# A change to a kernel

A Trainium2 kernel in Tile. Each change is traced through the code before it is run; then its result is given, and at the end why.

## The inputs

From the reference program:

~~~python
D_MODEL = 1024
BATCH = 1
SEQ = 1024
DEPTH = 1
HEAD_DIM = 64
N_ATTN_HEADS = 8
N_KV_GROUPS = 2
HEADS_PER_GROUP = N_ATTN_HEADS // N_KV_GROUPS
ATTN_WIDTH = N_ATTN_HEADS * HEAD_DIM
CONV_WIDTH = D_MODEL - ATTN_WIDTH
KV_WIDTH = N_KV_GROUPS * HEAD_DIM
N_BRANCH = 3
CMP_BLOCK = 32
CMP_STRIDE = 16
CMP_HIDDEN = 4 * HEAD_DIM
SEL_BLOCK = 64
SEL_TOPK = 16
WINDOW = 512
Q_BLOCK = 128
CONV_K = 3
D_FF = 4 * D_MODEL
IN_WIDTH = ATTN_WIDTH + 6 * KV_WIDTH + N_BRANCH * N_ATTN_HEADS + 3 * CONV_WIDTH
EPS = 1e-6
NEG = -1e30
FORCE_BONUS = 1e4
kernel_name = "nsa_shortconv_hymba_trunk"
_drawn_inputs = setup_inputs
def setup_inputs(seed: int = 0) -> dict:
    key = jax.random.key(seed)
    ks = jax.random.split(key, 16)
    f32 = jnp.float32
    def nrm(k, shape, scale):
        return jax.random.normal(k, shape, f32) * scale
    return {
        'x': nrm(ks[0], (BATCH, SEQ, D_MODEL), 1.0),
        'g_mix_norm': 1.0 + nrm(ks[1], (DEPTH, D_MODEL), 0.02),
        'w_in': nrm(ks[2], (DEPTH, D_MODEL, IN_WIDTH), D_MODEL ** -0.5),
        'g_q': 1.0 + nrm(ks[3], (DEPTH, HEAD_DIM), 0.02),
        'g_k': 1.0 + nrm(ks[4], (DEPTH, N_BRANCH, HEAD_DIM), 0.02),
        'pe_cmp': nrm(ks[5], (DEPTH, 2, CMP_BLOCK, HEAD_DIM), 0.1),
        'w_cmp1': nrm(ks[6], (DEPTH, 2, CMP_BLOCK * HEAD_DIM, CMP_HIDDEN), (CMP_BLOCK * HEAD_DIM) ** -0.5),
        'b_cmp1': nrm(ks[7], (DEPTH, 2, CMP_HIDDEN), 0.01),
        'w_cmp2': nrm(ks[8], (DEPTH, 2, CMP_HIDDEN, HEAD_DIM), CMP_HIDDEN ** -0.5),
        'b_cmp2': nrm(ks[9], (DEPTH, 2, HEAD_DIM), 0.01),
        'conv_w': nrm(ks[10], (DEPTH, CONV_K, CONV_WIDTH), CONV_K ** -0.5),
        'g_out': 1.0 + nrm(ks[11], (DEPTH, D_MODEL), 0.02),
        'w_o': nrm(ks[12], (DEPTH, D_MODEL, D_MODEL), (2 * DEPTH * D_MODEL) ** -0.5),
        'g_ffn_norm': 1.0 + nrm(ks[13], (DEPTH, D_MODEL), 0.02),
        'w_up': nrm(ks[14], (DEPTH, D_MODEL, D_FF), D_MODEL ** -0.5),
        'w_down': nrm(ks[15], (DEPTH, D_FF, D_MODEL), (2 * DEPTH * D_FF) ** -0.5),
    }
def setup_inputs(seed=0):
    import zlib
    import numpy as np
    out = dict(_drawn_inputs(seed))
    spreads = {}
    factors = {'g_mix_norm': 2.831,
     'g_q': 8.0,
     'g_k': 8.0,
     'b_cmp1': 8.0,
     'b_cmp2': 8.0,
     'g_out': 4.544,
     'g_ffn_norm': 4.103}
    for name, (base, spread) in spreads.items():
        noise = np.random.default_rng([zlib.crc32(name.encode()), seed]).standard_normal(out[name].shape)
        drawn = base * np.exp(spread * noise) if base else spread * noise
        out[name] = __import__('jax').numpy.asarray(drawn.astype(out[name].dtype))
    for name, factor in factors.items():
        out[name] = (out[name] * factor).astype(out[name].dtype)
    return out
~~~

## The kernel

This version passes the check below. Parts that the changes do not touch are left out, as marked.

~~~python
import heapq
from contextlib import ExitStack
import numpy as np
import concourse.bass as bass
import concourse.tile as tile
from concourse import mybir
from concourse._compat import with_exitstack
F32 = mybir.dt.float32
F32R = mybir.dt.float32r
BF16 = mybir.dt.bfloat16
AF = mybir.ActivationFunctionType
ALU = mybir.AluOpType
AX = mybir.AxisListType
PSUM = bass.MemoryType.PSUM
DRAM = bass.MemoryType.DRAM
P = 128
T = 1024
D = 1024
NT = T // P
KD = D // P
H = 8
G = 2
R = H // G
HD = 64
AW = H * HD
CW = D - AW
# ... lines 27 to 32 left out
QUADS = ((0, 1, 2, 3), (4, 5, 6, 7))
# ... lines 34 to 39 left out
C_KV = AW
C_GATE = AW + 6 * G * HD
C_CONV = C_GATE + 3 * H
# ... lines 43 to 59 left out
    left, right = (side(s) for s in pattern.split("->"))
# ... lines 61 to 77 left out
    def rearrange(self, pattern, **sizes):
        split, order, merged = axes(pattern, self.shadow.shape, sizes)
        s = self.shadow.reshape(split).transpose(order).view()
        s.shape = merged
        return self.step(s, lambda a: a.rearrange(pattern, **sizes))
    def bitcast(self, dt):
        return self.step(self.shadow, lambda a: a.bitcast(dt))
    def unsqueeze(self, k):
        return self.step(np.expand_dims(self.shadow, k), lambda a: a.unsqueeze(k))
    def to_broadcast(self, shape):
        return self.step(np.broadcast_to(self.shadow, shape), lambda a: a.to_broadcast(shape))
# ... lines 89 to 114 left out
        self.base, self.bases, self.raw, self.port, self.plus = None, [], set(), False, 0.0
# ... lines 116 to 123 left out
class Plan:
# ... lines 125 to 144 left out
    def pool(self, **kw):
        outer = self
        class Pool:
            def __enter__(self):
                self.bases, self.real, self.bufs = [], None, kw.get("bufs", 1)
                self.name, self.dram = kw["name"], kw.get("space") == DRAM
                self.psum = kw.get("space") == PSUM
                self.node = outer.pool_node(self.enter)
                return self
            def enter(self):
                self.real_pool = outer.tc.tile_pool(**kw)
                self.real = self.real_pool.__enter__()
            def __exit__(self, *a):
                if outer.done:
                    self.real_pool.__exit__(None, None, None)
                else:
                    n = outer.pool_node(lambda: self.real_pool.__exit__(None, None, None))
                    for b in self.bases:
                        n.preds.update(x.k for x in b.nodes + [b.node])
                    self.bases = None
            def tile(self, shape, dtype, name, tag=None, bufs=None):
                k = dict(name=name)
                if tag is not None:
                    k["tag"] = tag
                if bufs is not None:
                    k["bufs"] = bufs
                b = Base(self, shape, dtype, k)
                ring = outer.rings.setdefault((id(self), tag or name), [bufs or self.bufs])
                b.ring, b.node = ring, outer.node(None, [self.node])
                b.node.base = b
                if len(ring) > 1:
                    b.node.preds.add(ring[-1].node.k)
                ring.append(b)
                outer.bases.append(b)
                self.bases.append(b)
                def make():
                    b.tile = self.real.tile(shape, dtype, **k)
                b.node.do.append(make)
                return View(b, b.shadow, ())
        return Pool()
# ... lines 185 to 190 left out
    def op(self, name, engine, method, a, kw):
        views = [("" if i else "out", v) for i, v in enumerate(a)] + list(kw.items())
        views = [(k, v) for k, v in views if isinstance(v, View)]
        preds, raw, touched = set(), set(), []
# ... lines 195 to 241 left out
    follow = ()
# ... lines 243 to 290 left out
    def schedule(self, weight=lambda n: -.03 * n.k, rings=True):
# ... lines 292 to 341 left out
        while True:
# ... lines 343 to 358 left out
            for e in names:
                if ready[e]:
                    t = free[e]
                elif wait[e]:
# ... lines 363 to 441 left out
def trunk_layer(ctx, tc, x, g_mix_norm, w_in, g_q, g_k, pe_cmp, w_cmp1, b_cmp1, w_cmp2, b_cmp2,
                conv_w, g_out, w_o, g_ffn_norm, w_up, w_down, out):
    plan = Plan(tc)
# ... lines 445 to 449 left out
    conv_w, w_o, w_up, w_down = conv_w[0], w_o[0], w_up[0], w_down[0]
    def pool(stack, name, bufs=1, side=None, space=None):
        kw = {}
        if side is not None:
            kw["side"] = side
        if space is not None:
            kw["space"] = space
        return stack.enter_context(plan.pool(name=name, bufs=bufs, reuse_waits="tile", **kw))
    def tt(eng, o, a, b, op):
        eng.tensor_tensor(o, a, b, op=op)
    def copy_act(o, i, scale=1.0):
        nc.scalar.activation(o, i, AF.Copy, scale=scale)
# ... lines 462 to 464 left out
    def mm3(ps, ah, al, bh, bl, first, last, **kw):
        nc.tensor.matmul(ps, ah, bh, start=first, stop=False, **kw)
        nc.tensor.matmul(ps, ah, bl, start=False, stop=False, **kw)
        nc.tensor.matmul(ps, al, bh, start=False, stop=last, **kw)
    def dup(ap):
        return ap.unsqueeze(1).to_broadcast([P, 2, HD])
    cst = pool(ctx, "cst")
    st = pool(ctx, "st", bufs=3)
    ident = cst.tile([P, P], F32, name="ident")
    nc.gpsimd.memset(ident, 0.0)
    nc.gpsimd.affine_select(out=ident, in_=ident, pattern=[[-1, P]], compare_op=ALU.not_equal, fill=1.0, base=0,
                            channel_multiplier=1)
    mhalf = cst.tile([P, H], F32, name="mhalf")
# ... lines 478 to 481 left out
    nc.scalar.activation(warm, ones, AF.Exp)
    cols = cst.tile([P, 68], F32, name="cols")
    gates = cst.tile([P, NT, G, 3, R], F32, name="gates")
    rconv = cst.tile([P, NT], F32, name="rconv")
    rffn = cst.tile([P, NT], F32, name="rffn")
    qscale = cst.tile([P, H], F32, name="qscale")
    for h in range(H):
        nc.gpsimd.memset(qscale[:, h:h + 1], 0.125 * 2.0 ** (h + 1))
    G_MIX, G_FFN, G_OUT, CONV0, PE0 = 0, 8, 16, 24, 36
    def rsqrt(o, ss, n, scale):
        t = st.tile([P, n], F32, name="rs_t", tag=f"rs{n}")
        nc.vector.tensor_scalar(t, ss, scale, EPS, op0=ALU.mult, op1=ALU.add)
        nc.gpsimd.tensor_tensor(o, t, mhalf[:, :n], op=ALU.pow)
    yacc = {}
    dram = pool(ctx, "dram", space=DRAM)
    kv_d = dram.tile([T, 2 * G * HD], F32, name="kv_d")
# ... lines 498 to 524 stand in the diff
        if alloc is None:
            raw = wp.tile(shape, F32, name="w_raw", bufs=2)
            hi, lo = wp.tile(shape, F32R, name="w_hi"), wp.tile(shape, F32R, name="w_lo")
        else:
            raw, hi, lo = alloc(shape)
        nc.sync.dma_start(raw, src)
        if gcol is None:
            copy_act(hi, raw)
            tt(lo_eng or nc.gpsimd, lo, raw, hi.bitcast(F32), ALU.subtract)
        else:
            for j in range(shape[1]):
                c = cols[:, gcol + j:gcol + j + 1]
                copy_act(hi[:, j], raw[:, j], scale=c)
                nc.vector.scalar_tensor_tensor(lo[:, j], raw[:, j], c, hi[:, j].bitcast(F32),
                                               op0=ALU.mult, op1=ALU.subtract)
        return hi, lo
    wiv = w_in.rearrange("(k p) n -> p k n", p=P)
    def w_chunk(c0, n, lo_eng=None):
        return [w_piece(wiv[:, 2 * j:2 * j + 2, c0:c0 + n], [P, 2, n], gcol=G_MIX + 2 * j)
                for j in range(4)]
    with ExitStack() as a:
        xp = pool(a, "xp", bufs=2, side="right")
        xts = [xp.tile([P, D], F32, name="xt", tag="xt", bufs=8) for _ in range(NT)]
        plan.plus = 100.0
        nc.sync.dma_start(xts[0], x2d[0:P])
        plan.plus = 50.0
# ... lines 551 to 556 left out
        plan.plus = 0.0
        tp = psB.tile([P, 512], F32, name="tp", tag="tr", bufs=3)
        nc.tensor.transpose(tp[:, :68], rows, ident[:68, :68])
        nc.vector.tensor_copy(cols, tp[:, :68])
        def norm_in(tb):
            xt = xts[tb]
            junk = xp.tile([P, D], BF16, name="junk", tag="junk", bufs=1)
            ss = st.tile([P, 1], F32, name="ss")
            nc.scalar.activation(junk, xt, AF.Square, accum_out=ss)
            ri = st.tile([P, 1], F32, name="ri")
            rsqrt(ri, ss, 1, 1.0 / D)
            nc.vector.tensor_scalar(xt, xt, ri, None, op0=ALU.mult)
            for half in range(2):
                tp = psB.tile([P, 4, P], F32, name="tp", tag="tr", bufs=3)
                for j in range(4):
                    k = half * 4 + j
                    nc.tensor.transpose(tp[:, j], xt[:, k * P:(k + 1) * P], ident)
                d = (slice(None), slice(half * 4, half * 4 + 4), slice((tb % 4) * P, (tb % 4 + 1) * P))
                split_psum(hTh[tb // 4][d], hTl[tb // 4][d], tp)
        nc.sync.dma_start(xts[1], x2d[P:2 * P])
        norm_in(0)
        kv_pieces = w_chunk(C_KV, 512)
        for tb in range(2, NT):
            last = nc.sync.dma_start(xts[tb], x2d[tb * P:(tb + 1) * P])
            if tb == 5:
                plan.follow = (last,)
# ... lines 583 to 588 stand in the diff
        pss = [psB.tile([P, 512], F32, name="zp", tag="mm") for _ in tbs]
        for j, (wh, wl) in enumerate(pieces):
            for ps, tb in zip(pss, tbs):
                t = slice((tb % 4) * P, (tb % 4 + 1) * P)
                for i in range(2):
                    k = 2 * j + i
                    mm3(ps[:, :n], hTh[tb // 4][:, k, t], hTl[tb // 4][:, k, t], wh[:, i], wl[:, i],
                        k == 0, k == KD - 1)
# ... lines 597 to 605 stand in the diff
            nc.vector.tensor_reduce(ss, sq.rearrange("p (g d) -> p g d", g=G), axis=AX.X, op=ALU.add)
            ri = st.tile([P, G], F32, name="kri")
            rsqrt(ri, ss, G, 1.0 / HD)
            for g in range(G):
# ... lines 610 to 630 stand in the diff
        plan.follow = ()
        def compress_steps():
            for kv in range(2):
                yield
                ch = cp.tile([P, 16, HD], F32, name="ch")
                for g in range(G):
                    c0 = kv * G * HD + g * HD
                    nc.sync.dma_start(ch[g * 64:(g + 1) * 64],
                                      kv_d[:, c0:c0 + HD].rearrange("(i p) d -> i p d", p=16))
                A = {}
                for half in range(2):
                    A[half] = (cp.tile([P, 8, P], F32R, name=f"ah{half}"), cp.tile([P, 8, P], F32R, name=f"al{half}"))
                for q4 in range(2):
                    yield
                    tp = psB.tile([P, 4, P], F32, name="tp", tag="tr", bufs=3)
                    for j in range(4):
# ... lines 647 to 653 stand in the diff
                        ah, al = A[half]
                        n = P - half
                        d = slice(q4 * 4, q4 * 4 + 4)
                        copy_act(ah[:, d, :n], raw[:, :, half:])
                        tt(nc.gpsimd, al[:, d, :n], raw[:, :, half:], ah[:, d, :n].bitcast(F32), ALU.subtract)
                for half in range(2):
                    if half:
                        for a_ in A[half]:
# ... lines 662 to 677 stand in the diff
                nc.scalar.activation(th, th, AF.Tanh, scale=GELU_C)
                nc.vector.tensor_scalar(hx, hx, 0.5, None, op0=ALU.mult)
                nc.vector.scalar_tensor_tensor(hx, th, 1.0, hx, op0=ALU.add, op1=ALU.mult)
                yield
# ... lines 682 to 699 stand in the diff
                    rsqrt(ri, ss, 1, 1.0 / HD)
                    nc.vector.scalar_tensor_tensor(kcn.rearrange("p (a d) -> p a d", a=2), dup(kc), ri,
                                                   dup(gk_bc[:, 0]), op0=ALU.mult, op1=ALU.mult)
                else:
                    for g in range(G):
                        cps = psB.tile([P, 512], F32, name="cps", tag="mm")
# ... lines 706 to 730 stand in the diff
            nc.scalar.activation(sq, z, AF.Square)
            ss = st.tile([P, H], F32, name="qss")
            nc.vector.tensor_reduce(ss, sq.rearrange("p (h d) -> p h d", h=H), axis=AX.X, op=ALU.add)
            ri = st.tile([P, H], F32, name="qri")
# ... lines 735 to 803 stand in the diff
        KH = [kp.tile([P, KW], F32R, name=f"KH{g}") for g in range(G)]
        KL = kp.tile([P, KW], F32R, name="KL")
        half = [slice(g * HD, (g + 1) * HD) for g in range(G)]
        def split_keys(g, c0, n, ps):
            copy_act(KH[g][:, c0:c0 + n], ps)
            tt(nc.vector, KL[half[g], c0:c0 + n], ps[half[g]], KH[g][half[g], c0:c0 + n].bitcast(F32), ALU.subtract)
        d_sw = kp.tile([P, 1152], F32, name="d_sw")
        d_c = kp.tile([P, 120], F32, name="d_c")
        d_edge = d_sw[:, 512:640]
        for d_, n, step, base in ((d_sw[:, 0:512], 512, 1, -896), (d_sw[:, 512:1152], 640, 1, -512), (d_c, 120, 16, -865)):
            nc.gpsimd.iota(d_, pattern=[[step, n]], base=base, channel_multiplier=-1,
                           allow_small_or_imprecise_dtypes=True)
            nc.gpsimd.affine_select(d_, d_, pattern=[[-step, n]], compare_op=ALU.is_ge, fill=-1e30,
                                    base=-base, channel_multiplier=1)
        nc.gpsimd.affine_select(d_edge, d_edge, pattern=[[1, P]], compare_op=ALU.is_gt, fill=-1e30,
                                base=0, channel_multiplier=-1)
# ... lines 820 to 826 stand in the diff
            split_keys(g, 0, NCMP, tpk[:, 0, g * 64:(g + 1) * 64])
        psB_stack.close()
        cps_stack, psP_stack = ctx.enter_context(ExitStack()), ctx.enter_context(ExitStack())
        psP = pool(psP_stack, "psP", bufs=3, space=PSUM, side="right")
        psC = pool(cps_stack, "psC", space=PSUM, side="right")
        psS_stack = ExitStack()
        psS = pool(psS_stack, "psS", bufs=2, space=PSUM)
        q_load = []
        def scores(tb, g, Qt, filler):
            Qg, Qz = Qt
            W = (tb + 1) * P
            WW = min(W, 640)
            nm = st.tile([P, 3, R], F32, name="nm")
            sm = st.tile([P, 3, R], F32, name="sm")
            pc = pts[g].tile([P, R, NCMP], F32, name="pc", bufs=1)
            Ps = []
            k_w = NCMP + T + W - WW
            N = NCMP + W
            cuts = [N] if N <= 512 else [320, N] if N <= 640 else [N - 512, N] if N <= 1024 else [320, N - 512, N]
            pieces = []
            c0 = 0
            for c1 in cuts:
                parts = [] if c0 else [(0, 0, NCMP, 0)]
                o = max(c0, NCMP)
                parts.append((1, o - NCMP, c1 - o, o - c0))
                pieces.append((c0, c1 - c0, parts))
                c0 = c1
            if WW == 640:
                pieces.append((k_w + 384, 256, [(2, 384, 256, 0)]))
                pieces.append((k_w, 384, [(2, 0, 384, 0)]))
# ... lines 857 to 871 left out
            for sl, r in enumerate(HEADS):
# ... lines 873 to 876 left out
                dst = {0: pc[:, r], 2: pt[:, 0:WW], 1: pt[:, 640:640 + W]}
                seen = set()
                for _, group in banks:
# ... lines 880 to 883 left out
                    for k, m, s0, parts in group:
                        for b, off, n, x in parts:
# ... lines 886 to 889 left out
                            nc.vector.tensor_tensor_reduce(out=dst[b][:, off:off + n], in0=s_[:, s0 + x:s0 + x + n],
                                                           in1=dd[:, d0 + off:d0 + off + n],
                                                           scale=sc, scalar=acc if b in seen else 1e20,
                                                           op0=ALU.add, op1=ALU.min, accum_out=acc)
                            seen.add(b)
                for b in (1, 2):
                    nc.scalar.activation(dst[b], dst[b], AF.Exp, bias=nm[:, b, sl:sl + 1],
                                         scale=-1.0, accum_out=sm[:, b, sl:sl + 1])
# ... lines 898 to 911 left out
            for sl, r in enumerate(HEADS):
                o = dst_w[sl]
                tt(nc.gpsimd, o, o, rr[:, 2, sl:sl + 1].to_broadcast([P, WW]), ALU.mult)
            c = rr[:, 0].rearrange(order, j=2).unsqueeze(3).to_broadcast([P, 2, 2, NCMP])
            tt(nc.gpsimd, pv, pv, c, ALU.mult)
            return (Ps, pc), ra
        def queries(tb):
            Qs = []
            for g in range(G):
                qx = kp.tile([P, R, 2, HD], F32, name="qx", bufs=1)
                q_load.append(nc.sync.dma_start(qx.rearrange("p h a d -> p (h a d)"),
                                                q_d[tb * P:(tb + 1) * P, g * 512:(g + 1) * 512]))
                tp = psP.tile([P, 4, P], F32, name="tpq", tag="pt")
                for r in range(R):
                    nc.tensor.transpose(tp[:, r], qx[:, r].rearrange("p a d -> p (a d)"), ident)
                Qg = kp.tile([P, R, P], F32R, name="Qg", bufs=3)
                Qz = kp.tile([P, R, P], F32R, name="Qz", bufs=2)
                copy_act(Qg, tp)
                nc.gpsimd.memset(Qz[half[1 - g]].bitcast(F32), 0.0)
                nc.gpsimd.tensor_copy(Qz[half[g]], Qg[half[g]])
                Qs.append((Qg, Qz))
            return Qs
        ssc = psS.tile([P, 512], F32, name="s_")[:, :NT]
        plan.plus = -10.0
        for tb in range(NT):
            nc.tensor.matmul(ssc[:, tb:tb + 1], sqs[tb // 4][:, (tb % 4) * P:(tb % 4 + 1) * P], ones,
                             start=True, stop=True)
        plan.plus = 0.0
        rsqrt(rconv, ssc, NT, 1.0 / CW)
# ... lines 941 to 948 stand in the diff
        for it, tb in [*enumerate(ORDER)][6:] + [*enumerate(ORDER)][:6]:
            xt = xq.tile([P, D], F32, name="xt") if it >= 6 else y_tile([P, D], f"y{tb}")
            nc.sync.dma_start(xt, x2d[tb * P:(tb + 1) * P])
            t = slice(tb * P, (tb + 1) * P)
            for nh in range(2):
                n = slice(nh * 512, (nh + 1) * 512)
                tag, bufs = (("ot", 2), ("ot", 2), ("ms", 1))[(it * 2 + nh) % 3]
# ... lines 956 to 962 stand in the diff
                yacc[tb] = xt
            else:
                nc.gpsimd.dma_start(x1_d[tb * P:(tb + 1) * P], xt)
            for i in range(2):
                if kts:
                    k_transposes(*kts.pop(0))
            if it == 3:
                Qn = queries(ORDER[0])
                first = scores(ORDER[0], 0, Qn[0], [])
    b_stack.close()
    e1 = pool(ctx, "e1", side="right")
    with ExitStack() as c_:
        wo_p = pool(c_, "wo_p", bufs=4, side="right")
        pp_ = pool(c_, "pp_", bufs=2, side="right")
        c2 = c_.enter_context(ExitStack())
        pq = pool(c2, "pq", bufs=2, side="right")
        pts.append(pool(c2, "pt1", side="right"))
        wo_pc = []
        VC.append(pq.tile([P, G, P], F32R, name="vco", bufs=1))
        nc.gpsimd.memset(VC[1][:64].bitcast(F32), 0.0)
        copy_act(VC[1][64:], VC[0][:64].bitcast(F32))
        def load_wo():
            for c in range(4):
                wo_pc.append(w_piece(wov[:, c:c + 1], [P, 1, D], gcol=G_OUT + c,
                                     alloc=lambda sh: (e1.tile(sh, F32, name="w_raw", tag="x"), wo_p.tile(sh, F32R, name="w_hi"), wo_p.tile(sh, F32R, name="w_lo"))))
        def weigh(tb, g, probs, rr, osb):
            Ps, pc = probs
            nw = min(tb + 1, 5)
            steps = []
            og = osb[:, g * 256:(g + 1) * 256].rearrange("p (i j d) -> p j i d", i=2, j=2)
            def load(ins):
                n = len(ins)
                tp = psP.tile([P, 4, P], F32, name="tp", tag="pt")[:, :n]
# ... lines 996 to 1023 left out
            def drain(n):
                while len(fifo) > n:
                    ot, first, last, hl, v = fifo.pop(0)
# ... lines 1027 to 1029 left out
            def block(ot, first, last, ins, v):
                hl = load(ins)
# ... lines 1032 to 1041 left out
            steps.append(lambda: drain(0))
# ... lines 1043 to 1045 left out
        def finish(tb, osb):
# ... lines 1047 to 1049 left out
            ri = st.tile([P, 1], F32, name="ri")
            rsqrt(ri, ss, 1, 1.0 / AW)
            tp = psC.tile([P, 4, P], F32, name="tpo", tag="ms", bufs=1)
# ... lines 1053 to 1057 left out
            for nh in range(2):
# ... lines 1059 to 1061 left out
                for c in range(4):
                    wh, wl = wo_pc[c]
# ... lines 1064 to 1082 left out
        for it, tb in enumerate(order):
# ... lines 1084 to 1117 left out
            hop[name] = [pl_.tile([P, 4, 512], F32R, name=f"{name}{q}") for q in "hl"]
        def turn(name, tb, row):
            tp = bank_e("tp").rearrange("p (a b) -> p a b", a=4)
# ... lines 1121 to 1141 left out
        def up_raw(q):
            raw = (ex.tile([P, KD, 2 * P], F32, name="wu", tag="x") if q % 3 == 0 else
                   vp.tile([P, KD, 2 * P], F32, name="wu", tag=("vs", "vw")[q % 3 - 1]))
# ... lines 1145 to 1150 left out
        def split(pair, raw, eng):
            hi, lo = pair
# ... lines 1153 to 1157 left out
        UP = {"A11": ("B11", "X"), "A12": ("B21", "W"), "S2": ("T2", "X"), "S1": ("T1", "Z"), "S3": ("T3", "X"),
# ... lines 1159 to 1161 left out
        def product(A, ps, name):
            wh, wl = [k4(a) for a in w_unit()]
            split((wh, wl), A[name], LO[name])
            b, chain = UP[name]
# ... lines 1166 to 1168 left out
            bh, bl = hop[b]
            for k in range(4):
                mm3(ps[chain], wh[:, k], wl[:, k], bh[:, k], bl[:, k], start and k == 0, k == 3,
                    skip_group_check=True)
# ... lines 1173 to 1187 left out
        for tb in late[:-1]:
            differences(tb)
        for tb in late[:-1]:
# ... lines 1191 to 1206 left out
        for tb in late[:-1]:
            turn("B22", tb, rows[tb][1])
            turn("T4", tb, rows[mate(tb)][1])
        tb = late[-1]
# ... lines 1211 to 1296 left out
    def down_raw(q):
        raw = (vp.tile([P, 2, D], F32, name="wd", tag=("vs", "vw")[q % 2]) if q % 4 < 2 else
# ... lines 1299 to 1320 left out
        X = [None] * 4
# ... lines 1322 to 1355 left out
def kernel(**inputs):
# ... lines 1357 to 1363 left out
    for name in _INS:
        a = _np.ascontiguousarray(inputs[name])
        arrays[f"in_{name}_dram"] = a
        args.append(nc.dram_tensor(f"in_{name}_dram", a.shape, _mybir.dt.from_np(a.dtype), kind="ExternalInput").ap())
    for i, (shape, dtype) in enumerate(_OUTS):
        dt = _mybir.dt.from_np(_np.dtype(dtype))
        args.append(nc.dram_tensor(f"out_{i}_dram", shape, dt, kind="ExternalOutput").ap())
# ... lines 1371 to 1375 left out
~~~

## The check

Each version is built for the chip and then run in the instruction-level simulator with its race detector on. The run must end, and the outputs must be finite and agree with the reference within bounds. A version can fail by a data race, a semaphore race, a deadlock, NaN or inf, wrong values, a read of memory that it has not written, or a refusal by the build. The simulator fills memory that was never written with NaN and refuses most reads of bytes that still belong to an earlier tile. Tile gives a tile its slot at its first write; tiles of one tag take their slots in the order in which the code first writes them, while other ready work may be reordered; a deadlock over slots is found when the kernel is built.

## Change 1, to the kernel above

~~~diff
--- before.py
+++ after.py
@@ -498,27 +498,23 @@
     q_d = dram.tile([T, 2 * AW], F32, name="q_d")
     x1_d = dram.tile([T, D], F32, name="x1_d")
     x2_d = dram.tile([T, D], F32, name="x2_d")
+    k_d = [dram.tile([T, G * 2 * HD], F32, name=f"k_d{br}") for br in range(2)]
+    v_d = {br: dram.tile([T, G * 2 * HD], F32, name=f"v_d{br}") for br in "sw"}
     u_d = [dram.tile([7, P, 512], F32, name=f"u_d{q}") for q in range(NPAIR)]
-    yp = pool(ctx, "yp")
-    vp = pool(ctx, "vp")
-    def y_tile(shape, name):
-        return yp.tile(shape, F32, name=name, tag="y", bufs=6)
-    V = {br: vp.tile([P, NT, G, 2, HD], F32R, name=f"v{br}", tag=f"v{br}") for br in ("s", "w")}
-    VC = [vp.tile([P, G, P], F32R, name="vc")]
+    lp = pool(ctx, "lp")
+    VC = [lp.tile([P, G, P], F32R, name="vc")]
     nc.gpsimd.memset(VC[0][64:].bitcast(F32), 0.0)
-    us = [y_tile([P, T + 2], f"u{i}") for i in range(2)]
-    kn = [y_tile([P, 2, 2, G, 2 * HD], f"kn{i}") for i in range(4)]
-    tl_stack = ExitStack()
-    tlp = pool(tl_stack, "tlp")
-    kcn = tlp.tile([P, 2 * HD], F32, name="kcn")
-    gq_bc = tlp.tile([P, HD], F32, name="gq_bc")
-    gk_bc = tlp.tile([P, 3, HD], F32, name="gk_bc")
     ht_stack = ExitStack()
     htp = pool(ht_stack, "htp")
     hTh = [htp.tile([P, KD, 512], F32R, name=f"hTh{i}") for i in range(2)]
     hTl = [htp.tile([P, KD, 512], F32R, name=f"hTl{i}") for i in range(2)]
-    b_stack = ExitStack()
-    wp = pool(b_stack, "wp", bufs=6, side="right")
+    b_stack, wp_stack = ExitStack(), ExitStack()
+    twp = pool(b_stack, "twp", side="right")
+    kcn = twp.tile([P, 2 * HD], F32, name="kcn")
+    gq_bc = twp.tile([P, HD], F32, name="gq_bc")
+    gk_bc = twp.tile([P, 3, HD], F32, name="gk_bc")
+    TD = {n: [twp.tile([P, 4, 512], F32R, name=f"{n}{q}") for q in "hl"] for n in ("t1", "t2")}
+    wp = pool(wp_stack, "wp", bufs=4, side="right")
     psB_stack = ExitStack()
     psB = pool(psB_stack, "psB", bufs=5, space=PSUM)
     def w_piece(src, shape, gcol=None, alloc=None, lo_eng=None):
@@ -583,6 +579,8 @@
                 nc.gpsimd.dma_start(gq_bc, g_q.partition_broadcast(P))
                 nc.gpsimd.dma_start(gk_bc, g_k.partition_broadcast(P))
                 plan.follow = ()
+                tt(nc.vector, gk_bc, gk_bc, gq_bc.unsqueeze(1).to_broadcast([P, 3, HD]), ALU.mult)
+                plan.follow = ()
         for tb in range(1, NT):
             norm_in(tb)
     def z_tokens(pieces, tbs, n, steps=iter(()), per=0):
@@ -597,9 +595,47 @@
             for _ in range(per):
                 next(steps, None)
         return list(zip(tbs, pss))
+    tdp = pool(ht_stack, "tdp")
+    TD["t4"] = [tdp.tile([P, 4, 512], F32R, name=f"t4{q}") for q in "hl"]
+    def quarter(i, j):
+        return [a[j][:, 4 * i:4 * i + 4] for a in (hTh, hTl)]
+    TD["b11"], TD["b12"], TD["b21"], TD["b22"] = quarter(0, 0), quarter(0, 1), quarter(1, 0), quarter(1, 1)
+    def split_sum(o, k, raw):
+        hi, lo = [a[:, k] for a in TD[o]]
+        copy_act(hi, raw)
+        tt(nc.vector, lo, raw, hi.bitcast(F32), ALU.subtract)
+    def token_sums(tp_):
+        f = {n: [a.bitcast(F32) for a in TD[n]] for n in TD}
+        for k in range(4):
+            (b11h, b11l), (b12h, b12l), (b21h, b21l), (b22h, b22l) = \
+                [[a[:, k] for a in f[n]] for n in ("b11", "b12", "b21", "b22")]
+            a, b = [tp_.tile([P, 512], F32, name=n, bufs=2) for n in ("ta", "tb")]
+            tt(nc.vector, a, b12h, b11h, ALU.subtract)
+            tt(nc.vector, b, b12l, b11l, ALU.subtract)
+            tt(nc.vector, a, a, b, ALU.add)
+            split_sum("t1", k, a)
+            tt(nc.vector, b, b22h, a, ALU.subtract)
+            tt(nc.vector, b, b, b22l, ALU.add)
+            split_sum("t2", k, b)
+            a = tp_.tile([P, 512], F32, name="ta", bufs=2)
+            tt(nc.vector, a, b21h, b, ALU.subtract)
+            tt(nc.vector, a, a, b21l, ALU.add)
+            split_sum("t4", k, a)
+    def third_sum(tp_):
+        f = {n: [a.bitcast(F32) for a in TD[n]] for n in ("b12", "b22")}
+        for k in range(4):
+            (ah, al), (bh, bl) = [[a[:, k] for a in f[n]] for n in ("b12", "b22")]
+            a, b = [tp_.tile([P, 512], F32, name=n, bufs=1) for n in ("ta", "tb")]
+            tt(nc.vector, a, bh, ah, ALU.subtract)
+            tt(nc.vector, b, bl, al, ALU.subtract)
+            tt(nc.vector, a, a, b, ALU.add)
+            split_sum("b12", k, a)
+    sums_stack = ExitStack()
+    token_sums(pool(sums_stack, "tsp"))
     with ExitStack() as b1:
         zt = pool(b1, "zt", bufs=2, side="right")
-        def k_norm(src, br, dst):
+        def k_norm(src, br, tb):
+            dst = zt.tile([P, G, 2 * HD], F32, name="krow")
             sq = zt.tile([P, G * HD], F32, name="ksq")
             nc.scalar.activation(sq, src, AF.Square)
             ss = st.tile([P, G], F32, name="kss")
@@ -610,21 +646,24 @@
                 nc.vector.scalar_tensor_tensor(dst[:, g].rearrange("p (a d) -> p a d", a=2),
                                                dup(src[:, g * HD:(g + 1) * HD]),
                                                ri[:, g:g + 1], dup(gk_bc[:, br]), op0=ALU.mult, op1=ALU.mult)
+            nc.sync.dma_start(k_d[br - 1][tb * P:(tb + 1) * P], dst.rearrange("p g d -> p (g d)"))
         def v_split(src, br, tb):
-            v = V[br][:, tb]
+            v = zt.tile([P, G, 2, HD], F32R, name="vrow")
             s = src.rearrange("p (g d) -> p g d", g=G)
             copy_act(v[:, :, 0], s)
             tt(nc.gpsimd, v[:, :, 1], s, v[:, :, 0].bitcast(F32), ALU.subtract)
+            nc.sync.dma_start(v_d[br][tb * P:(tb + 1) * P], v.rearrange("p g a d -> p (g a d)").bitcast(F32))
         for tb, ps in (a for tbs in ((0, 1), (2, 3), (4, 5, 6, 7)) for a in z_tokens(kv_pieces, tbs, 512)):
             z = zt.tile([P, 512], F32, name="z")
             copy_act(z, ps)
             nc.scalar.dma_start(kv_d[tb * P:(tb + 1) * P], z[:, 0:256])
-            k_norm(z[:, 256:384], 1, kn[tb // 2][:, tb % 2, 0])
+            k_norm(z[:, 256:384], 1, tb)
             v_split(z[:, 384:512], "s", tb)
+        sums_stack.close()
         cs = b1.enter_context(ExitStack())
         cp = pool(cs, "cp", side="right")
         b1_bc = cp.tile([P, 2, 256], F32, name="b1_bc")
-        b2_bc = tlp.tile([P, 2, HD], F32, name="b2_bc")
+        b2_bc = cp.tile([P, 2, HD], F32, name="b2_bc")
         plan.follow = (last,)
         nc.gpsimd.dma_start(b1_bc, b_cmp1.partition_broadcast(P))
         nc.gpsimd.dma_start(b2_bc, b_cmp2.partition_broadcast(P))
@@ -647,7 +686,7 @@
                         pp = q4 * 4 + j
                         nc.tensor.transpose(tp[:, j], ch[:, 2 * pp:2 * pp + 2], ident)
                     for half in range(2):
-                        raw = zt.tile([P, 4, P], F32, name="araw")
+                        raw = cp.tile([P, 4, P], F32, name="araw", bufs=1)
                         c0 = PE0 + kv * 16 + half * 8 + q4 * 4
                         pe = cols[:, c0:c0 + 4].unsqueeze(2).to_broadcast([P, 4, P])
                         tt(nc.vector, raw, tp, pe, ALU.add)
@@ -662,16 +701,18 @@
                             nc.gpsimd.memset(a_[:, :, P - 1:P].bitcast(F32), 0.0)
                 w1v = w_cmp1[kv].rearrange("(k p) n -> p k n", p=P)
                 hp = psB.tile([P, 512], F32, name="hp", tag="mm")
-                for j in range(4):
+                for j in range(8):
                     yield
-                    wh, wl = w_piece(w1v[:, 4 * j:4 * j + 4], [P, 4, 256], lo_eng=nc.vector)
-                    for i in range(4):
-                        k = 4 * j + i
+                    wh, wl = w_piece(w1v[:, 2 * j:2 * j + 2], [P, 2, 256], lo_eng=nc.vector,
+                                     alloc=lambda sh: [wp.tile(sh, F32, name="w_raw", bufs=2)] +
+                                     [cp.tile(sh, F32R, name="w1" + n, tag="w1", bufs=3) for n in "hl"])
+                    for i in range(2):
+                        k = 2 * j + i
                         ah, al = A[k // 8]
                         mm3(hp[:, :256], ah[:, k % 8], al[:, k % 8], wh[:, i], wl[:, i], k == 0, k == 15)
-                hx = tlp.tile([P, 256], F32, name="hx")
+                hx = cp.tile([P, 256], F32, name="hx")
                 tt(nc.vector, hx, hp[:, :256], b1_bc[:, kv], ALU.add)
-                th = tlp.tile([P, 256], F32, name="th", tag="th")
+                th = cp.tile([P, 256], F32, name="th", tag="th")
                 tt(nc.vector, th, hx, hx, ALU.mult)
                 nc.vector.tensor_scalar(th, th, 0.044715, 1.0, op0=ALU.mult, op1=ALU.add)
                 tt(nc.vector, th, th, hx, ALU.mult)
@@ -682,18 +723,18 @@
                 tp = psB.tile([P, 4, P], F32, name="tp", tag="tr", bufs=3)
                 for j in range(2):
                     nc.tensor.transpose(tp[:, j], hx[:, j * P:(j + 1) * P], ident)
-                hT = tlp.tile([P, 2, P], F32, name="hT", tag="th")
+                hT = cp.tile([P, 2, P], F32, name="hT", tag="th")
                 nc.vector.tensor_copy(hT, tp[:, 0:2])
-                w2 = tlp.tile([P, 2, HD], F32, name="w2")
+                w2 = cp.tile([P, 2, HD], F32, name="w2")
                 nc.sync.dma_start(w2, w_cmp2[kv].rearrange("(j p) d -> p j d", p=P))
                 yield
                 if kv == 0:
                     cps = psB.tile([P, 512], F32, name="cps", tag="mm")
                     for j in range(2):
                         nc.tensor.matmul(cps[:, :HD], hT[:, j], w2[:, j], start=j == 0, stop=j == 1)
-                    kc = tlp.tile([P, HD], F32, name="kc")
+                    kc = cp.tile([P, HD], F32, name="kc")
                     tt(nc.vector, kc, cps[:, :HD], b2_bc[:, 0], ALU.add)
-                    sq = tlp.tile([P, HD], F32, name="kcsq")
+                    sq = cp.tile([P, HD], F32, name="kcsq")
                     ss = st.tile([P, 1], F32, name="ss")
                     nc.scalar.activation(sq, kc, AF.Square, accum_out=ss)
                     ri = st.tile([P, 1], F32, name="ri")
@@ -706,25 +747,13 @@
                         for j in range(2):
                             nc.tensor.matmul(cps[:64, :HD], hT[:, j, g * 64:(g + 1) * 64], w2[:, j],
                                              start=j == 0, stop=j == 1)
-                        vc = tlp.tile([64, HD], F32, name="vcr")
+                        vc = cp.tile([64, HD], F32, name="vcr")
                         tt(nc.vector, vc, cps[:64, :HD], b2_bc[:64, 1], ALU.add)
                         copy_act(VC[0][:64, g, 0:HD], vc)
                         tt(nc.vector, VC[0][:64, g, HD:], vc, VC[0][:64, g, 0:HD].bitcast(F32), ALU.subtract)
         steps = compress_steps()
-        pieces = w_chunk(C_KV + 512, 280)
-        for tb, ps in (a for tbs in QUADS for a in z_tokens(pieces, tbs, 280, steps, 1)):
-            z = zt.tile([P, 512], F32, name="z")
-            copy_act(z[:, :280], ps[:, :280])
-            k_norm(z[:, 0:128], 2, kn[tb // 2][:, tb % 2, 1])
-            v_split(z[:, 128:256], "w", tb)
-            e = st.tile([P, 3 * H], F32, name="ge")
-            nc.scalar.activation(e, z[:, 256:280], AF.Exp, scale=-1.0)
-            for g in range(G):
-                eg = e[:, g * 12:(g + 1) * 12].rearrange("p (i j b) -> p b j i", i=2, b=3)
-                nc.vector.tensor_scalar(gates[:, tb, g].rearrange("p b (j i) -> p b j i", j=2), eg, 1.0, 1e20,
-                                        op0=ALU.add, op1=ALU.min)
         pieces = w_chunk(0, 512, lo_eng=nc.vector)
-        for tb, ps in (a for tbs in QUADS for a in z_tokens(pieces, tbs, 512, steps, 1)):
+        for tb, ps in (a for tbs in (QUADS[1], (0,), (1,), (2,), (3,)) for a in z_tokens(pieces, tbs, 512, steps, 1)):
             z = zt.tile([P, 512], F32, name="z")
             copy_act(z, ps)
             sq = zt.tile([P, 512], F32, name="qsq", bufs=1)
@@ -735,69 +764,181 @@
             rsqrt(ri, ss, H, 1.0 / HD)
             tt(nc.vector, ri, ri, qscale, ALU.mult)
             qn = zt.tile([P, H, 2, HD], F32R, name="qn", bufs=1)
-            for h in range(H):
-                c = slice(h * HD, (h + 1) * HD)
-                nc.vector.scalar_tensor_tensor(z[:, c], z[:, c], ri[:, h:h + 1], gq_bc, op0=ALU.mult, op1=ALU.mult)
+            zh = z.rearrange("p (h d) -> p h d", h=H)
+            tt(nc.vector, zh, zh, ri.unsqueeze(2).to_broadcast([P, H, HD]), ALU.mult)
             for g in range(G):
                 zg = z[:, g * 256:(g + 1) * 256].rearrange("p (r d) -> p r d", r=R)
                 qg = qn[:, g * R:(g + 1) * R]
                 copy_act(qg[:, :, g], zg)
-                tt(nc.gpsimd, qg[:, :, 1 - g], zg, qg[:, :, g].bitcast(F32), ALU.subtract)
+                tt(nc.vector, qg[:, :, 1 - g], zg, qg[:, :, g].bitcast(F32), ALU.subtract)
             nc.sync.dma_start(q_d[tb * P:(tb + 1) * P], qn.rearrange("p h a d -> p (h a d)").bitcast(F32))
         for _ in steps:
             pass
+        cs.close()
+        wc_stack = ExitStack()
+        wc = pool(wc_stack, "wc")
+        pieces = w_chunk(C_KV + 512, 280)
+        for tb, ps in (a for tbs in (QUADS[1], (0, 1), (2,), (3,)) for a in z_tokens(pieces, tbs, 280)):
+            z = zt.tile([P, 512], F32, name="z")
+            copy_act(z[:, :280], ps[:, :280])
+            k_norm(z[:, 0:128], 2, tb)
+            v_split(z[:, 128:256], "w", tb)
+            e = st.tile([P, 3 * H], F32, name="ge")
+            nc.scalar.activation(e, z[:, 256:280], AF.Exp, scale=-1.0)
+            for g in range(G):
+                eg = e[:, g * 12:(g + 1) * 12].rearrange("p (i j b) -> p b j i", i=2, b=3)
+                nc.vector.tensor_scalar(gates[:, tb, g].rearrange("p b (j i) -> p b j i", j=2), eg, 1.0, 1e20,
+                                        op0=ALU.add, op1=ALU.min)
+    wp_stack.close()
+    third_sum(wc)
     with ExitStack() as b2:
         mcp = pool(b2, "mcp", side="right")
         MCh = mcp.tile([P, 4, T], F32R, name="MCh")
         MCl = mcp.tile([P, 4, T], F32R, name="MCl")
         b2z = b2.enter_context(ExitStack())
-        cz = pool(b2z, "cz", bufs=2, side="right")
-        def z_chan(piece, th):
-            wh, wl = piece
-            ps = psB.tile([P, 512], F32, name="zc", tag="mm")
-            for k in range(KD):
-                mm3(ps, wh[:, k], wl[:, k], hTh[th][:, k], hTl[th][:, k], k == 0, k == KD - 1)
-            return ps
-        sqs = [cz.tile([P, 512], F32, name=f"sqs{th}", bufs=1) for th in range(2)]
-        for c in range(4):
-            def cpiece(which):
-                c0 = C_CONV + which * CW + c * P
-                return w_piece(wiv[:, :, c0:c0 + P], [P, KD, P], gcol=G_MIX)
-            u = us[c % 2]
+        cz = pool(b2z, "cz", side="right")
+        sqs = [cz.tile([P, 512], F32, name=f"sqs{th}") for th in range(2)]
+        def us_tile(name):
+            return cz.tile([P, T + 2], F32, name=name, tag="u", bufs=3)
+        def half_tile(name):
+            return cz.tile([P, 512], F32, name=name, tag="ct", bufs=3)
+        def channels(c0, c1):
+            A = {}
+            for j in range(2):
+                raw = wc.tile([P, 4, 2, P], F32, name="wcr", bufs=4)
+                ks = slice(4 * j, 4 * j + 4)
+                if c1 == c0 + P:
+                    nc.sync.dma_start(raw.rearrange("p k i n -> p k (i n)"), wiv[:, ks, c0:c0 + 2 * P])
+                else:
+                    for i, c in enumerate((c0, c1)):
+                        nc.sync.dma_start(raw[:, :, i], wiv[:, ks, c:c + P])
+                for k in range(4):
+                    copy_act(raw[:, k], raw[:, k], scale=cols[:, G_MIX + 4 * j + k:G_MIX + 4 * j + k + 1])
+                A[f"A1{j + 1}"], A[f"A2{j + 1}"] = raw[:, :, 0], raw[:, :, 1]
+            PART = {"A11": ("b11", "X"), "S1": ("t1", "Z"), "S2": ("t2", "X"), "A12": ("b21", "W"),
+                    "S3": ("b12", "X"), "S4": ("b22", "Z"), "A22": ("t4", "X")}
+            ps = {}
+            for name, (b, chain) in PART.items():
+                hi, lo = [wc.tile([P, 4, P], F32R, name=f"wcu{q}", bufs=3) for q in "hl"]
+                copy_act(hi, A[name])
+                tt(nc.vector, lo, A[name], hi.bitcast(F32), ALU.subtract)
+                if name == "A11":
+                    tt(nc.vector, A["A11"], A["A11"], A["A21"], ALU.subtract)
+                    tt(nc.vector, A["A21"], A["A21"], A["A22"], ALU.add)
+                    A["S3"], A["S1"] = A["A11"], A["A21"]
+                    A["S2"] = wc.tile([P, 4, P], F32, name="wcs", bufs=1)
+                    tt(nc.vector, A["S2"], A["A22"], A["S3"], ALU.subtract)
+                if name == "A12":
+                    tt(nc.vector, A["A12"], A["A12"], A["S2"], ALU.subtract)
+                    A["S4"] = A["A12"]
+                if chain not in ps:
+                    ps[chain] = psB.tile([P, 512], F32, name="z" + chain, tag="mm")
+                bh, bl = TD[b]
+                for k in range(4):
+                    mm3(ps[chain], hi[:, k], lo[:, k], bh[:, k], bl[:, k], k == 0 and name in ("A11", "A12", "S1"),
+                        k == 3, skip_group_check=True)
+                yield name, ps[chain]
+        def u_pair(c):
+            u = us_tile("u")
+            u0, u1 = u[:, 2:514], u[:, 514:1026]
             nc.vector.memset(u[:, 0:2], 0.0)
-            piece = cpiece(0)
-            for th in range(2):
-                ps = z_chan(piece, th)
-                copy_act(u[:, 2 + th * 512:2 + (th + 1) * 512], ps)
-            piece = cpiece(1)
-            for th in range(2):
-                ps = z_chan(piece, th)
-                a = u[:, 2 + th * 512:2 + (th + 1) * 512]
-                tt(nc.vector, a, ps, a, ALU.mult)
-            piece = cpiece(2)
-            next(steps, None)
+            for name, ps in channels(C_CONV + c * P, C_CONV + CW + c * P):
+                if name == "A11":
+                    copy_act(u0, ps)
+                elif name == "A12":
+                    tt(nc.vector, u0, ps, u0, ALU.add)
+                elif name == "S2":
+                    copy_act(u1, ps)
+                elif name == "S1":
+                    a = half_tile("ca")
+                    copy_act(a, ps)
+                elif name == "S3":
+                    tt(nc.vector, a, ps, a, ALU.add)
+                elif name == "S4":
+                    tt(nc.vector, u1, ps, u1, ALU.add)
+                    tt(nc.gpsimd, u1, u1, a, ALU.mult)
+                else:
+                    tt(nc.vector, u0, ps, u0, ALU.mult)
+            v = us_tile("cv")
             cw = [cols[:, CONV0 + j * 4 + c:CONV0 + j * 4 + c + 1] for j in range(3)]
             for th in range(2):
                 o = th * 512
-                v = cz.tile([P, 512], F32, name="cv", bufs=1)
-                nc.vector.tensor_scalar(v, u[:, o:o + 512], cw[0], None, op0=ALU.mult)
+                vh = v[:, o:o + 512]
+                nc.vector.tensor_scalar(vh, u[:, o:o + 512], cw[0], None, op0=ALU.mult)
                 for j in (1, 2):
-                    nc.vector.scalar_tensor_tensor(v, u[:, o + j:o + j + 512], cw[j], v,
-                                                   op0=ALU.mult, op1=ALU.add)
-                ps = z_chan(piece, th)
-                tt(nc.vector, v, ps, v, ALU.mult)
-                copy_act(MCh[:, c, o:o + 512], v)
-                tt(nc.gpsimd, MCl[:, c, o:o + 512], v, MCh[:, c, o:o + 512].bitcast(F32), ALU.subtract)
-                ceng = nc.vector if c == 3 else nc.gpsimd
-                if c == 0:
-                    tt(nc.gpsimd, sqs[th], v, v, ALU.mult)
+                    nc.vector.scalar_tensor_tensor(vh, u[:, o + j:o + j + 512], cw[j], vh, op0=ALU.mult, op1=ALU.add)
+            return v
+        def conv_out(c, th, vh):
+            t = slice(th * 512, (th + 1) * 512)
+            copy_act(MCh[:, c, t], vh)
+            tt(nc.gpsimd, MCl[:, c, t], vh, MCh[:, c, t].bitcast(F32), ALU.subtract)
+            ceng = nc.vector if c >= 2 else nc.gpsimd
+            if c == 0:
+                tt(nc.gpsimd, sqs[th], vh, vh, ALU.mult)
+            else:
+                tt(ceng, vh, vh, vh, ALU.mult)
+                tt(ceng, sqs[th], sqs[th], vh, ALU.add)
+        wov = w_o.rearrange("(k p) n -> p k n", p=P)
+        wo_raw = []
+        for c in (0, 2):
+            vs = [u_pair(c + i) for i in range(2)]
+            v = [[a[:, th * 512:(th + 1) * 512] for th in range(2)] for a in vs]
+            for name, ps in channels(C_CONV + 2 * CW + c * P, C_CONV + 2 * CW + (c + 1) * P):
+                if name == "A11":
+                    t0 = half_tile("c0")
+                    copy_act(t0, ps)
+                    for i in range(2 * c):
+                        raw = us_tile("wor")[:, :D] if i == 2 else wc.tile([P, D], F32, name="wor", tag="wcr", bufs=4)
+                        nc.sync.dma_start(raw, wov[:, 4 + i])
+                        wo_raw.append(raw)
+                elif name == "A12":
+                    tt(nc.vector, t0, ps, t0, ALU.add)
+                    tt(nc.gpsimd, v[0][0], v[0][0], t0, ALU.mult)
+                    conv_out(c, 0, v[0][0])
+                elif name == "S2":
+                    t1 = half_tile("c1")
+                    copy_act(t1, ps)
+                elif name == "S1":
+                    a = half_tile("ca")
+                    copy_act(a, ps)
+                elif name == "S3":
+                    tt(nc.vector, a, ps, a, ALU.add)
+                    tt(nc.gpsimd, v[1][1], v[1][1], a, ALU.mult)
+                    conv_out(c + 1, 1, v[1][1])
+                elif name == "S4":
+                    tt(nc.vector, t1, ps, t1, ALU.add)
+                    tt(nc.gpsimd, v[0][1], v[0][1], t1, ALU.mult)
+                    conv_out(c, 1, v[0][1])
                 else:
-                    tt(ceng, v, v, v, ALU.mult)
-                    tt(ceng, sqs[th], sqs[th], v, ALU.add)
+                    tt(nc.vector, v[1][0], ps, v[1][0], ALU.mult)
+                    conv_out(c + 1, 0, v[1][0])
+        pieces = []
+        for c in range(4):
+            hi, lo = [a[:, 2 * (c % 2):2 * (c % 2) + 2] for a in TD[("t2", "t1")[c // 2]]]
+            g = cols[:, G_OUT + 4 + c:G_OUT + 5 + c]
+            r = wo_raw[c].rearrange("p (j n) -> p j n", j=2)
+            for j in range(2):
+                copy_act(hi[:, j], r[:, j], scale=g)
+                nc.vector.scalar_tensor_tensor(lo[:, j], r[:, j], g, hi[:, j].bitcast(F32), op0=ALU.mult, op1=ALU.subtract)
+            pieces.append((hi, lo))
         tpk = psB.tile([P, 4, P], F32, name="tpk", tag="tr", bufs=3)
         nc.tensor.transpose(tpk[:, 0], kcn, ident)
+        wc_stack.close()
         ht_stack.close()
-        tl_stack.close()
+        yp = pool(ctx, "yp")
+        vp = pool(ctx, "vp")
+        def y_tile(shape, name):
+            return yp.tile(shape, F32, name=name, tag="y", bufs=6)
+        V = {br: vp.tile([P, NT, G, 2, HD], F32R, name=f"v{br}", tag=f"v{br}") for br in "sw"}
+        kn = {}
+        for br in range(2):
+            for qd in range(2):
+                kn[br, qd] = y_tile([P, 4, G, 2 * HD], f"kn{br}{qd}")
+                nc.sync.dma_start(kn[br, qd].rearrange("p t g d -> p t (g d)"),
+                                  k_d[br][qd * 512:(qd + 1) * 512].rearrange("(t p) n -> p t n", p=P))
+        for br in "sw":
+            nc.sync.dma_start(V[br].rearrange("p t g a d -> p t (g a d)").bitcast(F32),
+                              v_d[br].rearrange("(t p) n -> p t n", p=P))
         kp_stack = ExitStack()
         kp = pool(kp_stack, "kp")
         KW = NCMP + 2 * T
@@ -820,7 +961,7 @@
         def k_transposes(g, br, qd):
             tp = psP.tile([P, 4, P], F32, name="tp", tag="pt")
             for j in range(4):
-                nc.tensor.transpose(tp[:, j], kn[qd * 2 + j // 2][:, j % 2, br, g], ident)
+                nc.tensor.transpose(tp[:, j], kn[br, qd][:, j, g], ident)
             c0 = NCMP + br * T + qd * 512
             split_keys(g, c0, 512, tp.rearrange("p a b -> p (a b)"))
         for g in range(G):
@@ -941,8 +1082,6 @@
         b2z.close()
         pts = [pool(kp_stack, "pt0")]
         xq = pool(b2, "xq", bufs=1, side="right")
-        wov = w_o.rearrange("(k p) n -> p k n", p=P)
-        pieces = [w_piece(wov[:, 4 + c:5 + c], [P, 1, D], gcol=G_OUT + 4 + c) for c in range(4)]
         kts = [(i % 2, i // 2 % 2, i // 4) for i in range(8)]
         for i in range(4):
             k_transposes(*kts.pop(0))
@@ -956,7 +1095,7 @@
                 ps = psC.tile([P, 512], F32, name="wc", tag=tag, bufs=bufs)
                 for c in range(4):
                     wh, wl = pieces[c]
-                    mm3(ps, MCh[:, c, t], MCl[:, c, t], wh[:, 0, n], wl[:, 0, n], c == 0, c == 3)
+                    mm3(ps, MCh[:, c, t], MCl[:, c, t], wh[:, nh], wl[:, nh], c == 0, c == 3)
                 nc.vector.scalar_tensor_tensor(xt[:, n], ps, rconv[:, tb:tb + 1], xt[:, n],
                                                op0=ALU.mult, op1=ALU.add)
             if it < 6:
~~~

### Trace

1. The hunks in order.
   - Pools: `yp`, `vp` and `tlp` leave the front. `k_d` and `v_d` (DRAM) and `lp` arrive. `twp` holds `kcn`, `gq_bc`, `gk_bc`, `t1` and `t2`. `wp` drops to 4 buffers in its own `wp_stack`.
   - `gk_bc` is multiplied by `gq_bc`; the q loop drops `gq_bc`.
   - `tdp`, `token_sums` and `third_sum` add sums of the four quarters of `hTh`/`hTl`.
   - `k_norm` and `v_split` go through `zt` tiles to DRAM.
   - `compress_steps` moves its tiles to `cp`, with w1 in 8 pieces under tag `w1`, bufs=3.
   - The 280-column chunk moves after compression, and `wc` opens.
   - The convolution becomes a seven-product scheme: `channels`, `u_pair`, `conv_out`.
   - `w_o` pieces go into `TD["t2"]` and `TD["t1"]`. `yp`, `vp`, `V` and `kn` open late and load from DRAM.
   - `k_transposes` and the `wh[:, nh]` index follow the new layouts.

2. SBUF at compression, does it fit? Old bytes per partition: y 6*4128=24768, V 16384, vc 1024, tlp 5376, htp 65536, wp 57344, zt 15360, cp 22528; the sum is 208320. New: lp 1024, htp 65536, tdp 16384, twp 34304, wp 40960, zt 15360 (krow 2048, ksq 1024, vrow 2048, z 4096, qsq 2048, qn 4096), cp 34560 (ch 4096, A 16384, b1 2048, b2 512, araw 2048, w1 6144, hx and th 2048, the small ones 1280). That is 208128, or 192 bytes less.
   After `cs.close()`, `wc` takes wcr 16384, wcu 12288, wcs 2048, ta and tb 4096 = 34816, for a total of 208384, which is 64 more than the old peak. `cst` prints at about 1760. The visible `st` tags (rs1, rs2, rs8, six statistics, ge, nm, sm) come to 1536, with some unseen. The sum fits, though part of `st` is left out.
   In the convolution: 1024+65536+16384+34816+34304+32768 (MC)+22624 (cz) = 207456, lower.

3. Stack order. On the left, `tsp` closes before `wc` opens, and `wc_stack.close()` precedes `ht_stack.close()`. On the right, `cp` closes inside `zt`, then `zt`, then `wp_stack`, and then `mcp` opens above `twp`. Every close is last-in first-out.

4. Gain folding. `kcn` and both `k_norm` calls read `gk_bc` after the vector multiply, so each score carries gq*gk once. The removed `gq_bc` in the q loop is balanced.

5. Can tag `w1` (3 slots) jam? Piece 0 takes hi and lo, piece 1 takes hi, and piece 1's lo waits for one of piece 0's two tiles. That is released by piece 0's matmuls, which need only piece 0's own tiles. The alloc lambda returns one raw plus two tiles, matching `raw, hi, lo = alloc(shape)`. No cycle here.

6. The algebra. `token_sums` gives T1=B12-B11, T2=B22-T1 and t4=B21-T2. `third_sum` gives B22-B12 in place, after the last `z_tokens` read of `hTh`. In `channels`, S3=A11-A21, S1=A21+A22, S2=A22-S3, S4=A12-S2. Chain X holds P1, then +S2T2, +S3T3, +A22*t4; Z holds S1T1 then +S4B22; W holds A12B21. Then C11=X1+W, C12=X2+Z2, C22=X3+Z1 and C21=X4, which `u_pair` and the output loop form at the right yields. Starts fall on A11, S1 and A12 only. Each chain has its own bank, and the Trainium skill's PSUM page says a later matmul without first_mm adds where the bit is set, so mid-chain reads followed by more adds are sound. The algebra is correct.

7. Slots: `channels` uses 3 of 5 "mm" banks. In the last call, three `wor` tiles share `wcr` (4 slots) with that call's two raws; the third waits for a raw whose last use is the S3 split, and that does not need `wor`. The `u` tag has 3 slots; the fourth (`v` of c=1) takes over `u` of c=0, already finished. These waits end.

8. Who first writes `sqs`? `sqs = [cz.tile([P, 512], F32, name=f"sqs{th}") for th in range(2)]` has no memset. The only initialisation is in `conv_out`: `if c == 0: tt(nc.gpsimd, sqs[th], vh, vh, ALU.mult)`. Otherwise it runs `tt(ceng, sqs[th], sqs[th], vh, ALU.add)`. Does the c=0 call come first for both halves? The order follows `PART`: A11, S1, S2, A12, S3, S4, A22. In the first pass, c=0:
   - A12: `conv_out(c, 0, v[0][0])`, chunk 0, half 0, initialises `sqs[0]`.
   - S3: `conv_out(c + 1, 1, v[1][1])`, chunk 1, half 1, takes the else arm on gpsimd and reads `sqs[1]`.
   - S4: `conv_out(c, 1, v[0][1])`, chunk 0, half 1, only now writes `sqs[1]` with the product.
   - A22: `conv_out(c + 1, 0, v[1][0])` adds to `sqs[0]`, which is initialised.

9. Could reordering rescue the S3 add? Both S3's add and S4's multiply write `sqs[1]`, so the recorded order stands: the add is traced first and both are gpsimd instructions on the same bytes. The old code looped th=0,1 inside each c, so all c=0 squares came before c=1; the new product order breaks that for half 1 only. The add reads a tile that no instruction has written. Its bytes in `cz` lie in space released by `wp` and `zt`, or were never written. Had the read been let through, the S4 multiply would overwrite it and chunk 1's squares would be lost from half 1 of `rconv`, giving finite wrong values.

10. The remaining places. `kn[br, qd]` as [4, G, 128] from `(t p) n -> p t n` matches `kn[br, qd][:, j, g]`. `V` loads 256 columns from `v_d` in the same g, a, d order. The `pieces` views [P,2,512] from t2 and t1 are written after the products that read them, and `wh[:, nh]` selects the same columns. `b_stack` keeps `twp` until after the output loop.

11. The `sqs[1]` read is certain on every schedule and comes before any use of its loss in `rconv`. Of the rest, only the `wc` space sum is close, and it appears to fit. The forecast is a refused read of unwritten or stale bytes, with wrong values as the fallback if that read were allowed.

Verdict before the run: it reads memory that it has not written, or goes out of bounds (chance of passing: 4 in 100).

### Result

The version read memory that it had not written, or went out of bounds.

~~~text
RuntimeError: Attempt to read data for sbuf tensor sqs1_2068 (id: 417) accessed memory that's potentially conflicting with
  - w_lo_1502 (line 181, id: 332)
~~~

## Trying a fix

Steps 8 and 9 found this: `sqs1` is the tile added to before its first write, and `w_lo` is the `wp` tile whose old bytes it covers. This repair makes each half's first traced square the initialising write: chunk 0 for half 0, chunk 1 for half 1.

~~~diff
--- before.py
+++ after.py
@@ -874,5 +874,5 @@
             tt(nc.gpsimd, MCl[:, c, t], vh, MCh[:, c, t].bitcast(F32), ALU.subtract)
             ceng = nc.vector if c >= 2 else nc.gpsimd
-            if c == 0:
+            if c == th:
                 tt(nc.gpsimd, sqs[th], vh, vh, ALU.mult)
             else:
~~~

With `c == th`, the A12 call (0, 0) and the S3 call (1, 1) write `sqs` first. The S4 call (0, 1), the A22 call (1, 0) and chunks 2 and 3 add. No tile or byte is new; squaring `vh` in place for (0, 1) follows its last other use. What remains is a fault beyond the stopped read: rounding in the seven-product sums, or the later pools and loads. A pass is likelier than not. Chance of passing: 79 in 100.

The patched version passed the check.

The run confirms that the patched version ends with no refused read and agrees with the reference within the check's bounds; it was not run on a chip. `c == th` cures the fault: each half's first traced square is the product, and every other call adds. It puts in no extra order and gives up nothing that the change set out to do. The seven-product sums and the late loads passed as a whole; no run tested them one by one.

## Why change 1 failed

The deciding rule, that most reads of bytes that still belong to an earlier tile are refused, is the checker's, and the message reports the refused read; the missing first write is in the code. Before the change the loop order made `c == 0` the same as first.

A chip would be harmed too (not run): the late product would overwrite the earlier sum, leaving `rconv` wrong in half 1.

The trace in hindsight. The forecast was right. Steps 8 and 9 decided it, and step 9's fallback of lost squares also follows from the code.

Recounted and standing: 208320 as the sum at compression, 208128, 208384 and 207456. One remark of step 2 is false: 208320 was not the old peak. The old convolution kept `yp`, `vp`, `tlp`, `htp` and the 14 `wp` slots open under `mcp` (32768) and `cz` (6144), which comes to 209344 with `y` at 24768, so 208384 lies 960 below that and not 64 above the old peak. The forecast does not rest on it. In step 5 the word "only" is too strong: piece 0's matmuls also read the `A` tiles through `ah, al = A[k // 8]`. Those tiles take no `w1` slot and do not wait for piece 1, so the step's conclusion stands.

Step 2 rested partly on left-out `st` and `cst` tiles. The first run reached the simulator, so the build accepted the space, and the slot doubts of steps 5 and 7 ended in no deadlock. The patched version passed, so the gain folding and the algebra of steps 4 and 6 hold within the check's bounds.

To carry over. When a change reorders the calls that feed an accumulator whose first write hangs on a loop index such as `c == 0`, list the new call order for each accumulator separately and confirm that the writing arm comes first in every one.
